# A change to a kernel

A Trainium2 kernel in Tile. Each change is traced through the code before it is run; then its result is given, and at the end why.

## The inputs

From the reference program:

~~~python
D_MODEL = 1024
BATCH = 1
SEQ = 512
DEPTH = 1
N_META = 16
SSM_WIDTH = D_MODEL // 2
SSM_GROUP = 16
SSM_GROUPS = SSM_WIDTH // SSM_GROUP
SSM_STATE = 64
MLSTM_WIDTH = D_MODEL // 2
MLSTM_HEADS = 4
MLSTM_HEAD_DIM = MLSTM_WIDTH // MLSTM_HEADS
MLSTM_CHUNK = 64
QK_CONV = 4
FFN_DIM = 2816
FFN_CONV = 3
NORM_EPS = 1e-6
PAD_LOG_INPUT_GATE = -1e4
IN_WIDTHS = (SSM_WIDTH, MLSTM_WIDTH, MLSTM_WIDTH, MLSTM_WIDTH, MLSTM_WIDTH, MLSTM_HEADS, MLSTM_HEADS, D_MODEL, D_MODEL)
IN_SPLITS = tuple(int(s) for s in np.cumsum(IN_WIDTHS)[:-1])
N_IN = int(sum(IN_WIDTHS))
HEAD_DIM = 64
MEM_LEN = 256
NEG = -1e30
SCALE = HEAD_DIM ** -0.5
A_HEADS = 4
A_CONFIGS = ((128, 1), (512, 4), (2048, 16))
B_HEADS = 4
SB_BLOCK = 128
C_HEADS = 4
C_KV_HEADS = 2
C_WINDOW = 128
D_HEADS = 4
MOBA_BLOCK = 256
MOBA_TOPK = 3
MOBA_QCHUNK = 16
BAND_BLOCK = 128
REL_BUCKETS = 32
REL_MAX_DIST = 2048
A_BIAS_LO = 0
C_BIAS_LO = A_HEADS
D_BIAS_LO = A_HEADS + C_HEADS
X_HEADS = 4
X_HEAD_DIM = 64
def setup_inputs(seed=0):
    out = dict(first_inputs(seed))
    for name, value in second_inputs(seed + 1).items():
        if name != "x":
            out[name + "_2"] = value
    return out
def setup_inputs(seed=0):
    import zlib
    import numpy as np
    out = dict(_drawn_inputs(seed))
    spreads = {}
    factors = {'g_mix_post': 3.23,
     'ssm_lambda_re': 64.0,
     'b_qk_conv': 4.404,
     'g_head_norm': 3.774,
     'g_ffn_pre': 3.265,
     'g_ffn_post': 4.838,
     'b_ffn_conv': 4.753,
     'g_mix_2': 4.73,
     'g_group_2': 5.546,
     'sinks_2': 24.613,
     'g_cross_2': 8.0,
     'g_mem_2': 8.0,
     'g_mlp_2': 4.581,
     'g_final_2': 7.386}
    for name, (base, spread) in spreads.items():
        noise = np.random.default_rng([zlib.crc32(name.encode()), seed]).standard_normal(out[name].shape)
        drawn = base * np.exp(spread * noise) if base else spread * noise
        out[name] = __import__('jax').numpy.asarray(drawn.astype(out[name].dtype))
    for name, factor in factors.items():
        out[name] = (out[name] * factor).astype(out[name].dtype)
    return out
~~~

## The kernel

This version passes the check below. Parts that the changes do not touch are left out, as marked.

~~~python
import math
from contextlib import ExitStack
import numpy as np
import concourse.bass as bass
import concourse.tile as tile
from concourse import mybir
from concourse._compat import with_exitstack
from concourse.masks import make_identity
FT = mybir.dt.float32
FR = mybir.dt.float32r
AF = mybir.ActivationFunctionType
OP = mybir.AluOpType
# ... lines 13 to 15 left out
P = 128
DM = 1024
KT = DM // P
SEQ = 512
NM = 16
L = SEQ + NM
# ... lines 22 to 40 left out
TAIL = [(T0, 258), (T0 + 258, 256)]
HALF = [(NM, 256), (NM + 256, 256)]
WHOLE = [(NM, SEQ)]
# ... lines 44 to 54 left out
class Net:
    def __init__(self, ctx, tc, I, out, dump=None):
        self.ctx, self.tc, self.nc, self.I, self.out = ctx, tc, tc.nc, I, out
# ... lines 58 to 62 left out
        self.wst = ent("wst", 3)
        self.whi = ent("whi", 3)
# ... lines 65 to 73 left out
        self.ones = c.tile([P, P], FT, name="ones")
        nc.vector.memset(self.ones, 1.0)
        self.ones2 = c.tile([P, 2], FR, name="ones2")
        nc.vector.tensor_copy(self.ones2, self.ones[:, 0:2])
# ... lines 78 to 82 left out
        nc.gpsimd.affine_select(self.tri, self.ones, pattern=[[1, P]], compare_op=OP.is_ge, fill=0.0, base=0,
# ... lines 84 to 87 left out
    def split(self, hi, lo, src, gain=None):
        nc = self.nc
        if gain is None:
            nc.scalar.activation(hi, src, AF.Copy)
            nc.vector.tensor_tensor(lo, src, hi.bitcast(FT), OP.subtract)
        else:
            nc.scalar.activation(hi, src, AF.Copy, scale=gain)
            nc.vector.scalar_tensor_tensor(lo, src, gain, hi.bitcast(FT), OP.mult, OP.subtract)
    def weights(self, src, shape, own=None, ready=None):
# ... lines 97 to 100 left out
        if ready is not None:
            hi, lo = ((own or p).tile([P, 1024], FR, name=name) for p, name in ((self.whi, "whi"), (self.wlo, "wlo")))
# ... lines 103 to 105 left out
        st = self.wst.tile([P, 1024], FT, name="wst")
        nc.sync.dma_start(st[:, 0:n] if len(src.shape) == 2 else st[:, 0:n].rearrange("p (k c) -> p k c", k=src.shape[1]),
                          src)
        hi, lo = ((own or self.whi).tile([P, 1024], FR, name="whi"), (own or self.wlo).tile([P, 1024], FR, name="wlo"))
# ... lines 110 to 112 left out
    def split_early(self, pool, key, src):
        nc = self.nc
        d = self.ready[key] = self.dram.tile([2, P, 1024], FT, name=f"ready{len(self.ready)}")
        st = pool.tile([P, 1024], FT, name="pst")
        nc.gpsimd.dma_start(st, src)
        hi, lo = pool.tile([P, 1024], FR, name="phi"), st.bitcast(FR)
        self.split(hi, lo, st)
# ... lines 120 to 131 left out
        for (t0, n) in ranges:
# ... lines 133 to 136 left out
    def product(self, src, ranges, evac, m=P, after=None, own=None):
        nc = self.nc
        st = {}
        def load():
# ... lines 141 to 156 left out
        return load, pieces + ([after] if after else [])
# ... lines 158 to 167 left out
    def chain(self, jobs, last=None):
        loads = [job[0] for job in jobs] + [last]
        res = []
        for i, (_, pieces) in enumerate(jobs):
            nxt = loads[i + 1]
            res.append((lambda p=pieces[0], nxt=nxt: (nxt(), p())) if nxt else pieces[0])
            res += pieces[1:]
        return loads[0], res
# ... lines 176 to 182 left out
    def next_input(self, act=None, extra=None, more=1):
        act = act or self.act
        self.xh = [act.tile([P, L], FR, name=f"xh{k}") for k in range(KT)]
        self.xl = [act.tile([P, L], FR, name=f"xl{k}") for k in range(KT)]
# ... lines 187 to 191 left out
    def split_x(self, k, gname, t0, n):
        x = self.x[k][:, t0:t0 + n]
        self.split(self.xh[k][:, t0:t0 + n], self.xl[k][:, t0:t0 + n], x, self.p(gname, k))
# ... lines 195 to 198 left out
    def add_square(self, accs, x, k):
# ... lines 200 to 202 left out
        if k < len(accs):
            nc.scalar.activation(acc, x, AF.Square)
            return
        for c in range(0, n, 264):
            w = min(264, n - c)
            sq = self.nrm.tile([P, 264], FT, name="sq", bufs=2)[:, 0:w]
            nc.scalar.activation(sq, x[:, c:c + w], AF.Square)
            (nc.vector if k % len(accs) else nc.gpsimd).tensor_tensor(acc[:, c:c + w], acc[:, c:c + w], sq, OP.add)
    def rstd(self, *a, **kw):
        for _ in self.rstd_steps(*a, **kw):
            pass
        return self.r
    def rstd_wide(self, out, accs, t, width=DM, bank=None, late=False):
# ... lines 216 to 219 left out
        for j, acc in enumerate(accs):
            mm = nc.tensor.matmul(ps, self.ones, acc, start=j == 0, stop=j == len(accs) - 1)
# ... lines 222 to 230 left out
    def rstd_steps(self, pool, out, accs, n, width=DM, tag="rsr"):
# ... lines 232 to 237 left out
        for j, acc in enumerate(accs):
            for i in range(g):
                nc.tensor.matmul(ps[0:w, i:i + 1], acc[:, i * w:(i + 1) * w], self.ones[:, 0:1], start=i == j == 0,
# ... lines 241 to 250 left out
        if out is not None:
            yield
# ... lines 253 to 257 left out
    def ssm_setup(self, pool, tmp):
# ... lines 259 to 263 left out
        sg = pool.tile([P, 2], FT, name="sg")
        V.memset(sg[0:64, 0:1], 1.0)
        V.memset(sg[64:128, 0:1], -1.0)
        V.memset(sg[0:64, 1:2], -1.0)
        V.memset(sg[64:128, 1:2], 1.0)
        pos, neg = sg[:, 0:1], sg[:, 1:2]
# ... lines 270 to 291 left out
        yield
# ... lines 293 to 320 left out
        for at in (1, 2, 4):
            n = at
            cmul(pr[:, at + 1:at + 1 + n, :], pi[:, at + 1:at + 1 + n, :], pr[:, 1:1 + n, :], pi[:, 1:1 + n, :],
                 pr[:, at, :], pi[:, at, :], n)
# ... lines 325 to 375 left out
        for tr, ti, e in ((lor, loi, 3), (hir, hii, 6)):
            V.memset(tr[:, 0, :], 1.0)
            V.memset(ti[:, 0, :], 0.0)
            for n, at in ((1, e), (2, e + 1), (4, e + 2)):
                cmul(tr[:, n:2 * n, :], ti[:, n:2 * n, :], tr[:, 0:n, :], ti[:, 0:n, :], er[at], ei[at], n)
# ... lines 381 to 385 left out
    def ssm_tile(self, ft, ud, out):
# ... lines 387 to 391 left out
        for half in range(2):
# ... lines 393 to 400 left out
            yield
        kv = self.kd[g0:g0 + n].rearrange("g h x -> h g x")
        for half in range(2):
# ... lines 404 to 413 left out
            yield
# ... lines 415 to 417 left out
        for half in range(2):
# ... lines 419 to 427 left out
            yield
# ... lines 429 to 432 left out
        mt = self.ssmp.tile([P, n, 128], FT, name="mt")
        for j in range(TC):
            o = 16 + 16 * (TC - 1 - j)
            nc.sync.dma_start(mt[j * HG:(j + 1) * HG], kv[:, :, o:o + 128])
        yield
# ... lines 438 to 440 left out
        for b in range(2):
# ... lines 442 to 455 left out
            yield
# ... lines 457 to 467 left out
            yield
# ... lines 469 to 474 left out
            yield
# ... lines 476 to 479 left out
            yield
            yp = self.ptr.tile([P, 512], FT, name="tr")[:, 0:GB * NC].rearrange("p (g c) -> p g c", g=GB)
            for j in range(GB):
                g = b * GB + j
                nc.tensor.matmul(yp[:, j, :], mt[:, g, :], u[:, g, :], start=j == 0, stop=False)
# ... lines 485 to 487 left out
            yield
# ... lines 489 to 491 left out
        yield
        c0 = math.sqrt(2.0 / math.pi)
        th = self.ssmt.tile([P, TC, NC], FT, name="u")
        nc.scalar.activation(th, yv, AF.Square)
# ... lines 496 to 499 left out
    def gate_rows(self, pool):
        nc = self.nc
        V = nc.vector
        g8 = self.ring.tile([P, L], FT, name="r12")
        rows = []
        for i in range(2):
            t = self.ring.tile([P, L], FT, name=f"r{13 + i}")
# ... lines 507 to 512 left out
    def gate_scans(self, pool, g8, li, zf):
# ... lines 514 to 519 left out
        sp = self.ring.tile([P, L], FT, name="r15")
# ... lines 521 to 541 left out
        a = self.gate_sums
        ac = pool.tile([P, 5, 4], FT, name="acol")
        for i in range(5):
            s0, ns = (0, NM) if i == 0 else (NM + P * (i - 1), P)
            ps = self.ptr.tile([P, 512], FT, name="tr")
            nc.tensor.transpose(ps[0:ns, 0:P], a[:, s0:s0 + ns], self.ident)
            V.tensor_copy(ac[0:ns, i, :], ps[0:ns, 0:P:32])
        self.acol = ac
    def mlstm_inputs(self, h, raws, ins):
        nc = self.nc
        V = nc.vector
        for which, key in ((0, "q"), (1, "k")):
            raw = raws[which]
            ci = 4 * which + h
            acc = self.hp.tile([P, L], FT, name="cacc")
            nc.scalar.activation(acc, raw, AF.Identity, scale=self.p("w_qk", 4 * ci + 3), bias=self.p("b_qk", ci))
            for j in (2, 1, 0):
                d = 3 - j
                V.scalar_tensor_tensor(acc[:, d:L], raw[:, 0:L - d], self.p("w_qk", 4 * ci + j), acc[:, d:L], OP.mult,
                                       OP.add)
            yield
            s = self.hp.tile([P, L], FT, name="csil")
            nc.scalar.activation(s, acc, AF.Tanh, scale=0.5)
            V.scalar_tensor_tensor(s, s, 1.0, acc, OP.add, OP.mult)
            ins[key] = [self.hq.tile([P, L], FR, name=key + x) for x in "hl"]
            self.split(*ins[key], s, 0.5 if which == 0 else 0.5 * 128 ** -0.5)
            yield
        vf = raws[2]
        vh, vl = ins["v"] = [self.hv.tile([P, 5, P], FR, name=n) for n in ("vh", "vl")]
        ps = self.ptr.tile([P, 512], FT, name="tr")
        nc.tensor.transpose(ps[0:NM, 0:P], vf[:, 0:NM], self.ident)
        self.split(vh[0:NM, 0, :], vl[0:NM, 0, :], ps[0:NM, 0:P])
        yield
        ps = self.ptr.tile([P, 512], FT, name="tr")
        for i in range(4):
            nc.tensor.transpose(ps[:, i * P:(i + 1) * P], vf[:, NM + i * P:NM + (i + 1) * P], self.ident)
        self.split(vh[:, 1:5, :].rearrange("p a b -> p (a b)"), vl[:, 1:5, :].rearrange("p a b -> p (a b)"), ps)
        yield
        so = raws[3][:, T0:L]
        nc.scalar.activation(so, so, AF.Tanh, scale=0.5)
        ins["o"] = raws[3]
        ins["m"] = ins["mrow"]
    def decay_row(self, h, ins):
        t = ins["mrow"] = self.hp.tile([P, L], FT, name=f"nmb{h % 2}")
        row = self.nmd[h]
        self.nc.sync.dma_start(t, bass.AP(tensor=row.tensor, offset=row.offset, ap=[[0, P], [1, L]]))
    def mlstm_units(self, h, ins, yb):
        nc = self.nc
        V = nc.vector
        r0 = 32 * h
        row = self.rows[r0:r0 + 1, :]
        st = {}
        def unit(t0, n, bi, blocks):
            (qh, ql), (kh, kl), (vh, vl) = ins["q"], ins["k"], ins["v"]
            i, s0, ns = blocks[bi]
            ts = max(t0, s0)
            w = t0 + n - ts
            off = ts - t0
            last = bi == len(blocks) - 1
            sp = self.pst.tile([P, 512], FT, name="st")
            self.mm3(sp[0:ns, 0:w], [(kh[:, s0:s0 + ns], kl[:, s0:s0 + ns], qh[:, ts:ts + w], ql[:, ts:ts + w])])
            dt = self.hm.tile([P, 258], FT, name="dt")
            V.tensor_scalar(dt[0:ns, 0:w], ins["m"][0:ns, ts:ts + w], self.acol[0:ns, i, h:h + 1], 0.0, OP.add, OP.min)
            nc.scalar.activation(dt[0:ns, 0:w], dt[0:ns, 0:w], AF.Exp)
            if s0 + ns > ts:
                o, m = ts - s0, s0 + ns - ts
                nc.gpsimd.tensor_tensor(dt[0:ns, 0:m], dt[0:ns, 0:m], self.tri[0:ns, o:o + m], OP.mult)
            yield
            V.tensor_tensor(dt[0:ns, 0:w], sp[0:ns, 0:w], dt[0:ns, 0:w], OP.mult)
            sh, sl = (self.hm.tile([P, 258], FR, name=x) for x in ("sh", "sl"))
            self.split(sh[0:ns, 0:w], sl[0:ns, 0:w], dt[0:ns, 0:w])
            yield
            if bi == 0:
                st["num"] = self.pacc.tile([P, 512], FT, name="num")
                st["den"] = self.pacc.tile([P, 512], FT, name="den")
            num, den = st["num"], st["den"]
            self.mm3(num[:, off:n], [(vh[0:ns, i, :], vl[0:ns, i, :], sh[0:ns, 0:w], sl[0:ns, 0:w])],
                     start=bi == 0, stop=last)
            nc.tensor.matmul(den[0:2, off:n], self.ones2[0:ns], sh[0:ns, 0:w], start=bi == 0, stop=False)
            nc.tensor.matmul(den[0:2, off:n], self.ones2[0:ns], sl[0:ns, 0:w], start=False, stop=last)
            if not last:
                return
            sq = self.hm.tile([P, 258], FT, name="sqn")
            nc.scalar.activation(yb[:, t0:t0 + n], num[:, 0:n], AF.Copy, scale=self.p("g_head", h))
            nc.scalar.activation(row[:, t0:t0 + n], den[0:1, 0:n], AF.Square)
            nc.scalar.activation(sq[:, 0:n], num[:, 0:n], AF.Square)
            yield
            V.tensor_tensor(row[:, t0:t0 + n], row[:, t0:t0 + n], self.e2[r0:r0 + 1, t0:t0 + n], OP.max)
            y = yb[:, t0:t0 + n]
            V.scalar_tensor_tensor(y, ins["o"][:, t0:t0 + n], 1.0, y, OP.add, OP.mult)
            ss = self.pst.tile([P, 512], FT, name="st")
            nc.tensor.matmul(ss[0:1, 0:n], self.ones[:, 0:1], sq[:, 0:n], start=True, stop=True)
            V.scalar_tensor_tensor(row[:, t0:t0 + n], row[:, t0:t0 + n], EPS * P, ss[0:1, 0:n], OP.mult, OP.add)
        res = []
        for (t0, n) in TAIL:
            blocks = [(0, 0, NM)] + [(i, NM + P * (i - 1), P) for i in range(1, 5) if NM + P * (i - 1) < t0 + n]
            res += [unit(t0, n, bi, blocks) for bi in range(len(blocks))]
        return res
    def mixer(self):
        nc, tc = self.nc, self.tc
        V = nc.vector
        I = self.I
        with ExitStack() as es:
            mx = self.pool(es, "mx")
            self.ring = self.pool(es, "ring")
            self.yab = self.pool(es, "yab")
            self.negm, self.e2, self.rows = (mx.tile([P, L], FT, name=n) for n in ("negm", "e2", "rows"))
            V.memset(self.rows, 1.0)
            yas = [self.yab.tile([P, L], FT, name=f"ya{f}") for f in range(4)]
            sgs = [self.pool(es, "sgp")] * 4
            sga = [sgs[0].tile([P, LQ], FT, name=f"sga{f}") for f in range(4)]
            raws = {}
            def raw(i, h):
                t = raws[i, h] = self.ring.tile([P, L], FT, name=f"r{4 * h + i}")
                return self.product(I["w_in"][4 + 4 * i + h], FULL, lambda ps, t0, n: V.tensor_tensor(
                    t[:, t0:t0 + n], ps, self.rs[:, t0:t0 + n], OP.mult))
            def gate(f, out):
                def ev(ps, t0, n):
                    o = out()[:, t0 - T0:t0 - T0 + n]
                    V.tensor_tensor(o, ps, self.rs[:, t0:t0 + n], OP.mult)
                    nc.scalar.activation(o, o, AF.Tanh, scale=0.5)
                return self.product(I["w_in"][f], TAIL, ev)
            with ExitStack() as e2:
                self.ptr = self.pool(e2, "ptr", 2, PS)
                self.pmx = self.pool(e2, "pmx", 3, PS)
                ss = self.pool(e2, "ss")
                uds = []
                with tc.tile_pool(name="tmp0", bufs=1, side="right", reuse_waits="tile") as tmp:
                    self.next_input(extra=tmp, more=3)
                    rs = self.rs
                    def inputs(ft):
                        u = tmp.tile([P, TC, NC], FT, name="u", bufs=2)
                        uv = u.rearrange("p j c -> p c j")
                        ud = self.dram.tile([TC, P, NC], FT, name=f"ud{ft}")
                        uds.append(ud)
                        return self.product(
                            I["w_in"][ft], FULL,
                            lambda ps, t0, n: V.tensor_tensor(
                                uv[:, t0 // TC:(t0 + n) // TC, :], ps.rearrange("p (c j) -> p c j", j=TC),
                                rs[:, t0:t0 + n].rearrange("p (c j) -> p c j", j=TC), OP.mult),
                            after=lambda: nc.sync.dma_start(ud.rearrange("j p c -> p j c"), u))
                    jobs = [inputs(ft) for ft in range(4)]
                    jobs[0][0]()
                    load, pieces = self.chain([(lambda: None, jobs[0][1]), (lambda: None, jobs[1][1])] + jobs[2:])
                    setup = self.ssm_setup(ss, tmp)
                    next(setup)
                    self.x = [tmp.tile([P, L], FT, name=f"x{k}") for k in range(KT)]
                    for k in range(KT):
                        if k == 1:
                            jobs[1][0]()
                        nc.sync.dma_start(self.x[k], I["x"][:, k, :])
                    for k in range(KT):
                        self.split(self.xh[k], self.xl[k], self.x[k], self.p("g_mix_pre", k))
                    early = [0, 1, 3, 4, 7, 8, 10, 11, 14, 15]
                    for i in early:
                        pieces[i]()
                    for k in range(KT):
                        self.add_square(self.nacc, self.x[k], k)
                    self.log_exp_tables()
                    for (t0, n) in FULL:
                        known = self.rstd_wide(rs[:, t0:t0 + n], [a[:, t0:t0 + n] for a in self.nacc],
                                               tmp.tile([P, 264], FT, name=f"rw{t0}"),
                                               bank=self.ptr.tile([P, 512], FT, name="tr"), late=True)
                    for i, piece in enumerate(pieces):
                        if i not in early:
                            piece()
                    with tc.issue_after(known.ins):
                        for _ in setup:
                            pass
                self.ssmp = self.pool(e2, "ssmp", 2)
                self.ssmt = self.pool(e2, "ssmt")
                load, fill = self.chain([self.gate_rows(mx)] + [raw(i, h) for h in range(4) for i in range(4)] + [
                    gate(20 + f, lambda f=f: sga[f]) for f in range(4)])
                load()
                fill.insert(25, lambda: self.gate_columns(mx))
                first = 14
                for piece in fill[:first]:
                    piece()
                steps = []
                for ft in range(4):
                    steps += [self.ssm_tile(ft, uds[ft], yas[ft])] + [None] * 8
                self.weave([(steps + [None] * 8, fill[first:])])
                self.pmx = None
            sgp = self.pool(es, "sgp2")
            sgs += [sgp] * 4
            sga += [sgp.tile([P, LQ], FT, name=f"sga{f}") for f in range(4, KT)]
            mt = self.pool(es, "mtmp", 2)
            self.ybp = self.pool(es, "ybp")
            ybs = [self.ybp.tile([P, L], FT, name=f"yb{h}") for h in range(4)]
            gb = {}
            def gate_b(f):
                if f not in gb:
                    gb[f] = self.ring.tile([P, L], FT, name=f"r{f}")[:, 0:LQ]
                return gb[f]
            with ExitStack() as e2:
                self.ptr = self.pool(e2, "ptr", 1, PS)
                self.pst = self.pool(e2, "pst", 2, PS)
                self.pacc = self.pool(e2, "pacc", 1, PS)
                self.third = 3
                self.hp = self.pool(e2, "hp")
                self.hq = self.pool(e2, "hq", 2)
                self.hv = self.pool(e2, "hv", 2)
                self.hm = self.pool(e2, "hm", 2)
                ins = [{} for h in range(4)]
                prep = lambda h: self.mlstm_inputs(h, [raws[i, h] for i in range(4)], ins[h])
                gates = [gate(20 + f, lambda f=f: sga[f]) for f in range(4, KT)] + [
                    gate(28 + f, lambda f=f: gate_b(f)) for f in range(KT)]
                a2, b2 = [], []
                def pairs():
                    new = [self.act.tile([P, L], FR, name=f"{n}{k}") for k in range(KT) for n in ("xh", "xl")]
                    for f in range(4):
                        a2.append((new[2 * f], new[2 * f + 1]))
                        b2.append((new[2 * f + 8], new[2 * f + 9]))
                pre, glu = self.glu_jobs(yas, a2, sgp, mt)
                load, fill = self.chain(gates + glu)
                nglu = sum(len(p) for _, p in glu)
                fill[-nglu:-nglu] = pre + [pairs]
                load()
                for h in range(2):
                    self.decay_row(h, ins[h])
                for _ in prep(0):
                    pass
                units = []
                def prepare(h):
                    if h > 1:
                        self.decay_row(h, ins[h])
                    yield from prep(h)
                for h in range(4):
                    us = self.mlstm_units(h, ins[h], ybs[h])
                    units += ([prepare(h + 1)] if h < 3 else []) + us
                self.weave([(units, fill)])
                row = self.rows[:, T0:L]
                mg = []
                load, branch = self.branches(mg, sga, gb, a2, b2)
                for f in range(3):
                    load(f)
                nc.scalar.activation(row, row, AF.Ln, scale=1.0 / P)
                nc.scalar.activation(row, row, AF.Exp, scale=-0.5)
                for f in range(3):
                    branch(f, 0)
                for h in range(4):
                    for (t0, n) in TAIL:
                        ps = self.pst.tile([P, 512], FT, name="st")[:, 0:n]
                        nc.tensor.matmul(ps, self.ident[:, 32 * h:32 * h + 1].to_broadcast([P, P]),
                                         self.rows[:, t0:t0 + n], start=True, stop=True)
                        y = ybs[h][:, t0:t0 + n]
                        V.tensor_tensor(y, y, ps, OP.mult)
                        self.split(b2[h][0][:, t0:t0 + n], b2[h][1][:, t0:t0 + n], y, 0.5)
            if self.dump:
                for h in range(4):
                    self.dump("ya", h, yas[h])
                    self.dump("yb", h, ybs[h])
            self.third = 0
            self.pmx = self.pool(es, "pmx2", 3, PS)
            for f, i in [(0, 1)] + [fi for f in range(1, KT) for fi in ((f, 1), (f + 2, 0)) if fi[0] < KT]:
                branch(f, i)
            jobs = self.merge(self.pool(es, "memp"), mt, yas, ybs, mg, sgs)
        self.ffn(*jobs)
    def pool(self, es, name, bufs=1, space=None, side=None):
        kw = {"reuse_waits": "tile"}
        if space is not None:
            kw["space"] = space
        if side is not None:
            kw["side"] = side
        return es.enter_context(self.tc.tile_pool(name=name, bufs=bufs, **kw))
    def glu_jobs(self, yas, a2, sgp, mt):
        nc = self.nc
        st = {}
        names = [f"r{i}" for i in range(8, 15)]
        def first(f):
            pair = [self.ring.tile([P, L], FR, name=names.pop(0)) if names else
                    sgp.tile([P, L], FR, name="a1") for _ in range(2)]
            st[f] = pair
            self.split(pair[0][:, T0:L], pair[1][:, T0:L], yas[f][:, T0:L], 0.5)
        def load(i):
            st["w", i] = self.weights(self.I["w_glu"][i], (4, 256))
        def part(f, t0, n):
            ps = self.product_bank()
            self.mm3(ps[:, 0:n], self.terms(st["w", f // 2], (f % 2) * P, [st[i] for i in range(4)], t0, n, 4))
            sg = mt.tile([P, 258], FT, name="sg")[:, 0:n]
            nc.scalar.activation(sg, ps[:, 0:n], AF.Tanh, scale=0.5)
            nc.vector.scalar_tensor_tensor(sg, sg, 1.0, yas[f][:, t0:t0 + n], OP.add, OP.mult)
            self.split(a2[f][0][:, t0:t0 + n], a2[f][1][:, t0:t0 + n], sg, 0.25)
        pre = [lambda f=f: first(f) for f in range(4)]
        return pre, [(lambda i=i: load(i), [lambda f=f, r=r: part(f, *r) for f in (2 * i, 2 * i + 1) for r in TAIL])
                     for i in range(2)]
    def branches(self, mg, sga, gb, a2, b2):
        nc = self.nc
        V = nc.vector
        I = self.I
        free = [8, 9, 10, 11, 12, 13, 14, 15, 0, 1, 2, 3, 4, 5, 6, 7]
        ws = {}
        def branch(f, i):
            if f not in ws:
                load(f)
            wh, wl = ws[f]
            if i:
                mg.append([self.ring.tile([P, L], FR, name=f"r{j}") for j in free[2 * f:2 * f + 2]])
            for (t0, n) in TAIL:
                gs = (sga[f][:, t0 - T0:t0 - T0 + n], gb[f][:, t0 - T0:t0 - T0 + n])
                ps = self.product_bank()
                self.mm3(ps[:, 0:n], self.terms((wh[:, 4 * i:4 * i + 4], wl[:, 4 * i:4 * i + 4]), 0, (a2, b2)[i],
                                                t0, n, 4))
                V.scalar_tensor_tensor(gs[i], gs[i], 1.0, ps[:, 0:n], OP.add, OP.mult)
                if i:
                    nc.gpsimd.tensor_tensor(gs[0], gs[0], gs[1], OP.add)
                    self.split(mg[f][0][:, t0:t0 + n], mg[f][1][:, t0:t0 + n], gs[0], 0.5)
        def load(f):
            ws[f] = self.weights(I["w_ab"][f], (8, P))
        return load, branch
    def merge(self, mem, mt, yas, ybs, mg, sgs):
        nc = self.nc
        V = nc.vector
        I = self.I
        self.xp = self.pool(self.ctx, "xp", side="right")
        self.load_x(self.xp, I["x"], [nc.sync])
        self.bias_rows(mt)
        self.log_exp_tables()
        self.next_input()
        yo = [sgs[f].tile([P, LQ], FT, name=f"sga{f}") for f in range(KT)]
        memory = self.memory_input(mem)
        steps = memory
        for i, (t0, n) in enumerate(TAIL):
            acc = mt.tile([P, 258], FT, name="acc")[:, 0:n]
            for f in range(KT):
                w = self.weights(I["w_out"][f], (8, P))
                ps = self.product_bank()
                self.mm3(ps[:, 0:n], self.terms(w, 0, mg, t0, n, KT))
                accs = self.out_tile(mt, ps[:, 0:n], yo[f][:, t0 - T0:t0 - T0 + n], acc, f, "g_mix_post", KT - 1)
                for _ in range(2 if i == 0 or f > 4 else 1):
                    next(steps, None)
            for _ in steps:
                pass
            steps = self.post_norm(mt, [y[:, t0 - T0:t0 - T0 + n] for y in yo], accs, t0, n, "g_ffn_pre",
                                   self.product_bank)
        e2 = ExitStack()
        jobs = self.ffn_jobs(e2)
        load, early = self.chain(self.memory_keys(mem), jobs[0][0])
        early.insert(0, load)
        jobs[0] = (lambda: None, jobs[0][1])
        rest = []
        for load, pieces in jobs[0:3]:
            early += [load] + pieces[0:3]
            rest += pieces[3:]
        load, pieces = self.chain(jobs[3:])
        rest = [load] + rest + pieces
        for h in range(12):
            rest.insert(12 * h + 12, lambda h=h: self.bias_lines(h))
        self.zip_steps(steps, early)
        self.pmx = None
        return e2, rest
    def zip_steps(self, steps, fill):
        n, done = 12, 0
        for i in range(n):
            if next(steps, self) is self:
                break
            upto = len(fill) * (i + 1) // n
            for job in fill[done:upto]:
                job()
            done = upto
        for _ in steps:
            pass
        for job in fill[done:]:
            job()
        return ()
    def terms(self, w, c0, ys, t0, n, kt, k0=0, m=P):
        wh, wl = w
        return [(wh[:, k, c0:c0 + m], wl[:, k, c0:c0 + m], ys[k0 + k][0][:, t0:t0 + n], ys[k0 + k][1][:, t0:t0 + n])
                for k in range(kt)]
    def out_tile(self, pool, ps, y, acc, f, gname, apart=None):
        nc = self.nc
        nc.scalar.activation(y, ps, AF.Copy, scale=self.p(gname, f))
        if f == 0:
            nc.scalar.activation(acc, ps, AF.Square)
        else:
            sq = pool.tile([P, 258], FT, name="osq")[:, 0:ps.shape[-1]]
            nc.scalar.activation(sq, ps, AF.Square)
            if f == apart:
                return [acc, sq]
            nc.gpsimd.tensor_tensor(acc, acc, sq, OP.add)
    def post_norm(self, pool, ys, accs, t0, n, gnext, bank=None):
# ... lines 923 to 925 left out
        yield
        for k in range(KT):
# ... lines 928 to 931 left out
            yield
        yield from self.rstd_steps(self.nrm, self.rs[:, t0:t0 + n], [a[:, t0:t0 + n] for a in self.nacc], n,
                                   tag=f"rc{t0}")
        self.rcol[t0] = self.r
    def ffn_jobs(self, e2):
        nc = self.nc
        V = nc.vector
        I = self.I
# ... lines 940 to 942 left out
        for f in range(NFF):
# ... lines 944 to 961 left out
            def end(t=t, f=f):
                hi, lo = (self.fp.tile([P, SEQ], FR, name=f"h{x}{f}") for x in "hl")
                V.tensor_tensor(t["u"], t["u"], t["c"], OP.mult)
                self.split(hi, lo, t["u"])
                self.hid.append((hi, lo))
            jobs.append(self.product(I["w_gate"][f], TAIL, gate, after=conv))
            jobs.append(self.product(I["w_up"][f], HALF if f < 2 else WHOLE, up, after=end))
        return jobs
    def ffn(self, e2, rest):
        nc = self.nc
        I = self.I
        with ExitStack() as es:
            self.fp = self.pool(es, "fp")
            self.hid = hid = []
            with ExitStack() as e3:
                self.pmx = self.pool(e3, "pmx3", 3, PS)
                pool = self.pool(e3, "pre")
# ... lines 979 to 1006 left out
    def bias_rows(self, mt):
# ... lines 1008 to 1010 left out
        rel = mt.tile([32, 12], FT, name="rel", bufs=1)
# ... lines 1012 to 1022 left out
    def bias_lines(self, h):
        row = self.gd[h]
        self.nc.sync.dma_start(self.ed[h], bass.AP(tensor=row.tensor, offset=row.offset, ap=[[0, P], [1, 640]]))
# ... lines 1026 to 1028 left out
    def stack_q(self, qn, n=SEQ):
        nc = self.nc
        out = []
        for j in range(2):
            r, o = slice(64 * j, 64 * j + 64), slice(64 - 64 * j, 128 - 64 * j)
            qs = self.qk.tile([P, n], FR, name="qs")
# ... lines 1035 to 1038 left out
    def stack_k(self, kn):
        nc = self.nc
        out = []
        for j in range(2):
            r, o = slice(64 * j, 64 * j + 64), slice(64 - 64 * j, 128 - 64 * j)
            kh, kl = (self.qk.tile([P, SEQ], FR, name=t) for t in ("kh", "kl"))
# ... lines 1045 to 1050 left out
    def softmax_units(self, q, ks, v, vc, y, yr, window, bias=None, sink=None, keys=SEQ, tag=lambda pair: pair,
# ... lines 1052 to 1056 left out
        st = {}
        def unit(ti):
            pair, i = divmod(ti, 2)
            wins = [window(2 * pair + n) for n in range(2)]
# ... lines 1061 to 1067 left out
            qs, q0 = q(pair)
# ... lines 1069 to 1071 left out
            p = self.at.tile([P, keys], FT, name="e")[:, 0:w]
            nm, den = (self.at.tile([P, 1], FT, name=n) for n in ("nm", "den"))
# ... lines 1074 to 1077 left out
            else:
                V.tensor_reduce(nm, ps[:, 0:w], AX.X, OP.max, negate=True)
                nc.scalar.activation(p, ps[:, 0:w], AF.Exp, bias=nm, accum_out=den)
            yield
            if bias is not None:
                nc.scalar.activation(p, p, AF.Exp, scale=-1.0, bias=nm, accum_out=den)
            if sink is not None:
                e = self.at.tile([P, 1], FT, name="es")
                nc.scalar.activation(e, sink[0], AF.Exp, bias=nm)
                V.tensor_tensor(den, den, e, OP.add)
            V.reciprocal(den, den)
            V.tensor_scalar(p, p, den, None, OP.mult)
            yield
# ... lines 1091 to 1093 left out
            yield
            if i == 0:
                n = wins[1][1] - f0
                k = tag(pair)
                full = 1280 if k and keys == SEQ else 512
                st["p"] = [self.ap.tile([P, full], FR, name=f"{t}{k}")[:, 0:256 * n].rearrange(
# ... lines 1100 to 1102 left out
            at = (slice(None), slice(k0 - f0, k1 - f0), slice(i * P, (i + 1) * P))
            self.split(pth[at], ptl[at], src)
            if i == 0:
                return
            yield
            yp = self.ptr.tile([P, 512], FT, name="tr")
            (a0, a1), (b0, b1) = wins
            both = [j for j in range(nkt) if a0 <= j < a1 and b0 <= j < b1]
            jobs = [(j, 0, 256) for j in both]
            jobs += [(j, 0, P) for j in range(a0, a1) if j not in both]
# ... lines 1113 to 1117 left out
            nc.scalar.activation(y[yr, pair * 256:pair * 256 + 256], yp[0:64, 0:256], AF.Copy)
        return [unit(i) for i in range(4)]
    def stick_units(self, q, ks, v, vc, y, yr):
# ... lines 1121 to 1123 left out
        st = {}
        def unit(i):
            if i == 3:
                st["s"] = [self.ap.tile([P, 1280], FR, name=t) for t in ("pth1", "ptl1")]
# ... lines 1128 to 1134 left out
            e = self.at.tile([P, 512], FT, name="e")[:, 0:w]
# ... lines 1136 to 1138 left out
            yield
            V.scalar_tensor_tensor(e, z[:, 0:w], 0.0, e, OP.max, OP.add)
            G.tensor_tensor(e[:, 0:P], e[:, 0:P], self.strict, OP.mult)
            self.split(*st[i], e)
            yield
# ... lines 1144 to 1149 left out
            a = self.at.tile([P, 512], FT, name="e")[:, 0:w]
# ... lines 1151 to 1155 left out
            yield
            ah, al = (self.ap.tile([P, SEQ], FR, name=n)[:, 0:w] for n in ("pth0", "ptl0"))
            V.tensor_copy(ah, a)
            V.tensor_tensor(al, a, ah.bitcast(FT), OP.subtract)
            yield
# ... lines 1161 to 1169 left out
    def weave(self, sets):
# ... lines 1171 to 1176 left out
        for gens, fill in sets:
            gens = list(gens() if callable(gens) else gens)
            done = 0
            for n, g in enumerate(gens):
# ... lines 1181 to 1185 left out
                upto = len(fill) * (n + 1) // len(gens)
                for job in fill[done:upto]:
# ... lines 1188 to 1192 left out
    def hybrid(self):
        nc = self.nc
        V = nc.vector
        I = self.I
        with ExitStack() as es:
# ... lines 1198 to 1211 left out
            nc.gpsimd.affine_select(self.strict, self.ones, pattern=[[1, P]], compare_op=OP.is_gt, fill=0.0, base=0,
                                    channel_multiplier=-1)
            lower = c.tile([P, P], FT, name="lower")
            nc.gpsimd.affine_select(lower, self.ones, pattern=[[-1, P]], compare_op=OP.is_ge, fill=0.0, base=0,
                                    channel_multiplier=1)
            self.ntri = c.tile([P, P], FR, name="ntri")
            V.tensor_scalar(self.ntri, lower, -1.0, None, OP.mult)
            self.nones = c.tile([P, P], FR, name="nones")
            V.tensor_scalar(self.nones, self.ones, -1.0, None, OP.mult)
# ... lines 1221 to 1224 left out
            def pair(f, scale, then, ranges=WHOLE, own=None):
                st = {}
                def load():
# ... lines 1228 to 1247 left out
                return load, jobs + [lambda: then(st["t"])]
            def queries(name, j, ranges=WHOLE, own=None):
                return pair({"A": 0, "B": 6, "C": 12, "D": 16}[name] + j, 0.125,
                            lambda t: boxes[name].update({("q", j): self.stack_q(t)}), ranges, own)
            def keys(name, j, ranges=WHOLE, own=None):
                if name == "C":
                    return pair(14, 1.0, lambda t: boxes["C"].update({("k", 0): self.stack_k(t)}))
                return pair({"A": 2, "B": 8, "D": 18}[name] + j, 1.0,
                            lambda t: boxes[name].update({("k", j): self.stack_k(t)}), ranges, own)
            def new_v(name):
                pool = self.vx if name == "D" else self.vp
                boxes[name]["v"] = tuple(pool.tile([P, 4, 256], FR, name=n) for n in ("v2h", "v2l"))
                return boxes[name]["v"]
            def values(name):
                if name == "C":
                    def then(vf):
# ... lines 1264 to 1267 left out
                        self.split(vh[:, :, 0:P], vl[:, :, 0:P], pt.rearrange("p (a b) -> p a b", a=4))
                    return pair(15, 1.0, then)
                ws = []
                def load():
# ... lines 1272 to 1274 left out
                def tile_(t):
# ... lines 1276 to 1281 left out
                    self.split(vh[:, t, :], vl[:, t, :], ps[:, 0:256], col[:, t % 2:t % 2 + 1])
                return load, [lambda t=t: tile_(t) for t in range(4)]
            def finish(g):
# ... lines 1285 to 1289 left out
                for k in (2 * g, 2 * g + 1):
                    V.scalar_tensor_tensor(ys[k], ys[k], self.p("g_group_2", k), r, OP.mult, OP.mult)
                    out[k] = pieces(k)
                    self.split(*out[k], ys[k])
            pieces = lambda k: [self.act.tile([P, L], FR, name=f"{n}{k}")[:, 0:SEQ] for n in ("xh", "xl")]
            def finish_band(t0, n):
                s = slice(t0 - NM, t0 - NM + n)
                sq = [self.at.tile([P, SEQ], FT, name="e")[:, 0:n] for k in (4, 5)]
                for k in (4, 5):
                    nc.scalar.activation(sq[k - 4], ys[k][:, s], AF.Square)
                    if out[k] is None:
                        out[k] = pieces(k)
                r = self.at.tile([P, SEQ], FT, name="e")[:, 0:n]
                self.rstd_wide(r, sq, self.at.tile([P, SEQ], FT, name="e"), 256)
                for k in (4, 5):
                    y = ys[k][:, s]
                    V.scalar_tensor_tensor(y, y, self.p("g_group_2", k), r, OP.mult, OP.mult)
                    self.split(out[k][0][:, s], out[k][1][:, s], y)
            causal = lambda i: (0, i + 1)
            band = lambda i: (max(0, i - 1), i + 1)
            def heads(name, j):
                def gens():
                    box = boxes[name]
                    g = "ABCD".index(name)
                    if name == "C":
                        yield from band_heads(j)
                        return
                    for i in range(2):
                        h = 2 * j + i
                        y, yr, q = ys[2 * g + j], slice(64 * i, 64 * i + 64), box["q", j][i]
                        if name == "B":
                            yield from self.stick_units(q, box["k", j][i], box["v"], 64 * h, y, yr)
                            continue
                        e = self.bias_tile({"A": 0, "D": 8}[name] + h)
                        yield from self.softmax_units(lambda pair, q=q: (q, 256 * pair), box["k", j][i], box["v"],
                                                      64 * h, y, yr, causal, e)
                return gens
            def band_heads(pair):
                box = boxes["C"]
                if pair == 0:
                    for j in range(2):
                        ys[4 + j] = bt.tile([P, SEQ], FT, name="qkn")
                    for h in range(4):
                        j, i = divmod(h, 2)
                        q = box["q", j][i]
                        box["u", h] = self.softmax_units(
                            lambda pair, q=q: (q, 256 * pair), box["k", 0][j], box["v"], 64 * j, ys[4 + j],
                            slice(64 * i, 64 * i + 64), band, self.bias_tile(4 + h),
                            (self.par[:, sk + h:sk + h + 1], nsink[:, h:h + 1]),
                            tag=lambda pair, h=h: 1 if pair else h % 2, again=True)
                for h in range(4):
                    yield from box["u", h][2 * pair:2 * pair + 2]
            def project_out(f):
                st = {}
                def load():
# ... lines 1345 to 1351 left out
                return load, [make]
# ... lines 1353 to 1364 left out
            flat = [job for _, jobs in plan for job in jobs]
# ... lines 1366 to 1380 left out
            fill = expand(plan[0][1])
            early = [0, 1] + [7 * i + n for i in range(3) for n in (4, 5, 6)]
            self.zip_steps(self.steps, [fill[i] for i in early])
            self.tail.close()
            for i, job in enumerate(fill):
# ... lines 1386 to 1388 left out
            self.at = self.pool(e2, "at", 6)
# ... lines 1390 to 1398 left out
    def memory_input(self, mp):
# ... lines 1400 to 1404 left out
        for k in range(KT):
            mem = mp.tile([P, MEM], FT, name="mem", bufs=2)
            nc.sync.dma_start(mem, self.I["mem"][:, k, :])
            if k % 2 == 0:
                pair = [p.tile([P, L], FR, name=f"{n}{k // 2}") for n, p in (("ya", self.yab), ("yb", self.ybp))]
            for m, t in zip((mh, ml), pair):
                m.append(t[:, MEM * (k % 2):MEM * (k % 2) + MEM])
            self.split(mh[k], ml[k], mem, self.p("g_mem_2", k))
            self.add_square(macc, mem, k)
            yield
        yield from self.rstd_steps(mp, rm, macc, MEM)
        self.mcol = self.r
    def memory_keys(self, mp):
        I = self.I
# ... lines 1419 to 1422 left out
        def keys(f):
            st = {}
            def load():
                st["w"] = self.weights(I["w_xk"][f], (8, P))
            def make():
# ... lines 1428 to 1431 left out
                ks = [mp.tile([P, MEM], FR, name=t) for t in ("kh", "kl")]
                self.split(*ks, kn)
# ... lines 1434 to 1436 left out
            return load, [make]
        v = [mp.tile([P, 2, 256], FR, name=n) for n in ("vh", "vl")]
        ws = []
        def load():
            ws.extend(self.weights(I["w_xv"][c], (4, 256)) for c in range(2))
        def values(t):
# ... lines 1443 to 1446 left out
            self.split(v[0][:, t, :], v[1][:, t, :], ps[:, 0:256], self.mcol[:, t:t + 1])
# ... lines 1448 to 1450 left out
        return [keys(0), keys(1), (load, [lambda t=t: values(t) for t in range(2)])]
    def memory_load(self, pool):
        k = pool.tile([P, 8, MEM], FR, name="xk")
        v = pool.tile([P, 4, 256], FR, name="xv")
# ... lines 1455 to 1458 left out
    def cross(self, es, out):
        nc = self.nc
        V = nc.vector
        I = self.I
# ... lines 1463 to 1469 left out
        self.at = self.pool(es, "at3", 4)
# ... lines 1471 to 1476 left out
        def rest(i):
            def load():
# ... lines 1479 to 1489 left out
            return load, [[lambda f=f, h=h: make(f, *h) for f in (2 * i, 2 * i + 1)] for h in HALF]
# ... lines 1491 to 1499 left out
        def split_o(t0, n):
            s = slice(t0 - NM, t0 - NM + n)
            os_[t0] = [[cp.tile([P, 256], FR, name=f"o{x}{f}") for x in "hl"] for f in range(2)]
            for f in range(2):
                self.split(*os_[t0][f], o[f][:, s])
# ... lines 1505 to 1535 left out
        for h in range(4):
            q = lambda pair, h=h: (qs[HALF[pair][0], h // 2][h % 2], 0)
            units.append(self.softmax_units(q, kss[h], v, 64 * h, o[h // 2], slice(64 * (h % 2), 64 * (h % 2) + 64),
                                            lambda i: (0, 2), keys=MEM, tag=lambda pair, h=h: h % 2))
        by_pair = [[units[h][2 * pair + i] for h in range(4) for i in range(2)] for pair in range(2)]
# ... lines 1541 to 1549 left out
        fill = iter(mups[1][1][0:3])
        for f in range(KT):
            outputs(f, *B)
            next(fill, lambda: None)()
        self.factors(*B)
        for _, pieces in mups:
            for piece in pieces[3:6]:
                piece()
    def mlp_up(self, f, pool, tmp, ranges, own=None):
        nc = self.nc
        pair = []
        def ev(ps, t0, n):
            s = slice(t0 - NM, t0 - NM + n)
            if not pair:
                pair.extend(pool.tile([P, SEQ], FR, name=f"h{x}{f % 16}") for x in "hl")
                self.hid.append(pair)
# ... lines 1566 to 1568 left out
            self.split(pair[0][:, s], pair[1][:, s], r)
        return self.product(self.I["w_mup"][f], ranges, ev, own=own)
    def mlp(self):
        nc = self.nc
        V = nc.vector
        I = self.I
        with ExitStack() as es:
# ... lines 1576 to 1578 left out
            mt = self.pool(es, "mlpt", 2)
            rs = self.rs[:, NM:L]
            r2 = mp.tile([P, SEQ], FT, name="r2")
# ... lines 1582 to 1585 left out
            def finish(s, squares, n):
                r = fp.tile([P, n], FT, name="r", bufs=2)
                self.rstd_wide(r, squares, fp.tile([P, 256], FT, name="rw"))
                yield
# ... lines 1590 to 1593 left out
            for grp in range(2):
                if grp:
                    self.hid = []
                ups = [self.mlp_up(grp * 16 + f, self.me if f < 2 else mp, mt, WHOLE)
                       for f in range(len(self.hid), 16)]
                load, pieces = self.chain(ups)
                load()
# ... lines 1601 to 1603 left out
                for f in range(KT):
# ... lines 1605 to 1607 left out
                    for (t0, n) in HALF if last else WHOLE:
# ... lines 1609 to 1618 left out
                        t = mt.tile([P, SEQ], FT, name="dn")[:, 0:n]
# ... lines 1620 to 1623 left out
                        if last:
                            nc.scalar.activation(t, x, AF.Square)
# ... lines 1626 to 1629 left out
            for g in finals:
                for _ in g:
                    pass
@with_exitstack
def block_kernel(ctx, tc, I, out, dump=None):
# ... lines 1635 to 1671 left out
    by = np.arange(SEQ).reshape(4, 8, HG).transpose(0, 2, 1).reshape(-1)
# ... lines 1673 to 1742 left out
~~~

## The check

Each version is built for the chip and then run in the instruction-level simulator with its race detector on. The run must end, and the outputs must be finite and agree with the reference within bounds. A version can fail by a data race, a semaphore race, a deadlock, NaN or inf, wrong values, a read of memory that it has not written, or a refusal by the build. The simulator fills memory that was never written with NaN and refuses most reads of bytes that still belong to an earlier tile. Tile gives a tile its slot at its first write; tiles of one tag take their slots in the order in which the code first writes them, while other ready work may be reordered; a deadlock over slots is found when the kernel is built.

## Change 1, to the kernel above

~~~diff
--- before.py
+++ after.py
@@ -752,10 +752,12 @@
                     for f in range(4):
                         a2.append((new[2 * f], new[2 * f + 1]))
                         b2.append((new[2 * f + 8], new[2 * f + 9]))
-                pre, glu = self.glu_jobs(yas, a2, sgp, mt)
-                load, fill = self.chain(gates + glu)
-                nglu = sum(len(p) for _, p in glu)
-                fill[-nglu:-nglu] = pre + [pairs]
+                pre, glu, post = self.glu_jobs(yas, a2, mt)
+                ahead = 9
+                load, fill = self.chain(gates[0:ahead] + glu + gates[ahead:])
+                at = sum(len(p) for _, p in gates[0:ahead])
+                fill[at:at] = pre
+                fill += [pairs] + post
                 load()
                 for h in range(2):
                     self.decay_row(h, ins[h])
@@ -804,13 +806,11 @@
         if side is not None:
             kw["side"] = side
         return es.enter_context(self.tc.tile_pool(name=name, bufs=bufs, **kw))
-    def glu_jobs(self, yas, a2, sgp, mt):
+    def glu_jobs(self, yas, a2, mt):
         nc = self.nc
         st = {}
-        names = [f"r{i}" for i in range(8, 15)]
         def first(f):
-            pair = [self.ring.tile([P, L], FR, name=names.pop(0)) if names else
-                    sgp.tile([P, L], FR, name="a1") for _ in range(2)]
+            pair = [self.ring.tile([P, L], FR, name=f"r{i}") for i in (2 * f, 2 * f + 1)]
             st[f] = pair
             self.split(pair[0][:, T0:L], pair[1][:, T0:L], yas[f][:, T0:L], 0.5)
         def load(i):
@@ -820,11 +820,13 @@
             self.mm3(ps[:, 0:n], self.terms(st["w", f // 2], (f % 2) * P, [st[i] for i in range(4)], t0, n, 4))
             sg = mt.tile([P, 258], FT, name="sg")[:, 0:n]
             nc.scalar.activation(sg, ps[:, 0:n], AF.Tanh, scale=0.5)
-            nc.vector.scalar_tensor_tensor(sg, sg, 1.0, yas[f][:, t0:t0 + n], OP.add, OP.mult)
-            self.split(a2[f][0][:, t0:t0 + n], a2[f][1][:, t0:t0 + n], sg, 0.25)
+            y = yas[f][:, t0:t0 + n]
+            nc.vector.scalar_tensor_tensor(y, sg, 1.0, y, OP.add, OP.mult)
+        def halves(f, t0, n):
+            self.split(a2[f][0][:, t0:t0 + n], a2[f][1][:, t0:t0 + n], yas[f][:, t0:t0 + n], 0.25)
         pre = [lambda f=f: first(f) for f in range(4)]
         return pre, [(lambda i=i: load(i), [lambda f=f, r=r: part(f, *r) for f in (2 * i, 2 * i + 1) for r in TAIL])
-                     for i in range(2)]
+                     for i in range(2)], [lambda f=f, r=r: halves(f, *r) for r in TAIL for f in range(4)]
     def branches(self, mg, sga, gb, a2, b2):
         nc = self.nc
         V = nc.vector
~~~

### Trace

1. The diff, in order.
   - Hunk 1: `glu_jobs` now returns a third list `post` and takes no `sgp`. The jobs are chained as `gates[0:9] + glu + gates[9:]`. `pre` is inserted after the pieces of the first nine gates; `pairs` and then `post` go at the end of `fill`.
   - Hunk 2: the glu operand pairs move from ring tags r8 to r14 plus one sgp tag `a1` to ring tags r0 to r7.
   - Hunk 3: `part` writes its result in place into `yas[f]`. A new `halves` splits `yas[f]` into `a2[f]` after `pairs`. The factor 0.25 moves with it.

2. Which gates are the first nine? `gates = [gate(20 + f, lambda f=f: sga[f]) for f in range(4, KT)] + [gate(28 + f, lambda f=f: gate_b(f)) for f in range(KT)]`, with KT = 1024 // 128 = 8. The first comprehension gives f = 4, 5, 6, 7, so four jobs at indices 0 to 3. The second gives eight, at indices 4 to 11. So `gates[0:9]` holds the four sga jobs and gate_b for f = 0, 1, 2, 3, 4. The remaining `gates[9:]` is gate_b for f = 5, 6, 7.

3. Where does `pre` land? `chain` extends `res` by exactly one entry per piece: `pieces[0]`, possibly wrapped with the next load, then `pieces[1:]`. So `at`, the sum of the piece counts of nine jobs, is the index of the first glu piece. `fill[at:at] = pre` puts first(0) to first(3) directly after the last piece of gate_b(4). The weights of `glu[0]` are loaded in the first piece of that gate, before `pre`; this needs no operand of `pre`. The count closes.

4. Which ring tiles do those gates write? `gate_b(f)` does `gb[f] = self.ring.tile([P, L], FT, name=f"r{f}")[:, 0:LQ]`, and `ev` writes it with `V.tensor_tensor(o, ps, self.rs[...], OP.mult)` and a Tanh. So gb[0] is in tag r0, gb[1] in r1, up to gb[4] in r4. `self.ring = self.pool(es, "ring")` takes the default `bufs=1`: one slot per tag. The body of `product` that calls the evacuation is left out, but the pieces it returns are the whole job, and the gb writes of jobs 4 to 8 come from them, ahead of index `at`.

5. Which tiles does `first` write? `pair = [self.ring.tile([P, L], FR, name=f"r{i}") for i in (2 * f, 2 * f + 1)]`.
   - f = 0: r0, r1.
   - f = 1: r2, r3.
   - f = 2: r4, r5.
   - f = 3: r6, r7.

   Each is a new tile object of the same tag. The first write is the ScalarE Copy in `split`, into `pair[0][:, T0:L]`. So the order of tiles in tag r0 is raw(0, 0), gb[0], pair hi of f = 0. In r5 to r7 it is the raw, then the pair, then gb[5] to gb[7].

6. Are the raws in r0 to r7 finished by then? raw(i, h) is in r(4h + i), so r0 to r3 are head 0 and r4 to r7 head 1. The last readers are conv, transposes and `ins["o"]` in the units of heads 0 and 1. None of those reads needs a glu result through data. How the fill pieces fall among the units of head 1 depends on the distribution in `weave`, partly left out. It does not have to be decided, because of the next step.

7. Is gb[0] dead when the pair asks for r0? Its readers are in `branches`. `gs = (sga[f][...], gb[f][...])`, then for i = 1 `V.scalar_tensor_tensor(gs[i], gs[i], 1.0, ps[:, 0:n], OP.add, OP.mult)` and `nc.gpsimd.tensor_tensor(gs[0], gs[0], gs[1], OP.add)`. The calls `branch(f, 0)` for f = 0 to 2 and later `branch(0, 1)` all stand after `self.weave([(units, fill)])`, and the dictionary `gb` still returns the same tile. So gb[0] stays live to `branch(0, 1)`, long after first(0). The same holds for gb[1] to gb[4].

8. Does anything let `branch(0, 1)` run ahead of first(0)? Follow the data:
   - first(0) needs the slot r0, hence the release of gb[0], hence the GpSimd add in `branch(0, 1)`.
   - That add reads gs[0] = sga[0], written by `branch(0, 0)`, whose matmul takes `a2` through `(a2, b2)[i]`.
   - `a2[f]` is written by `halves`, which reads `yas[f]`, which `part` wrote from `sg`.
   - `sg` comes from `self.mm3(..., self.terms(st["w", f // 2], ..., [st[i] for i in range(4)], t0, n, 4))`, which reads all four pairs, st[0] = (r0, r1) among them.

   So the pair in r0 waits for gb[0], and the last reader of gb[0] waits for that pair. This is a cycle by true data dependence, and reordering of ready work cannot break it.

9. Could the tile take the slot with gb[0] still in it, giving stale reads in place of a wait? A slot is freed by a release that depends on all accessors of the tile, and with one slot the new tile's first write must wait for it. Tiles of one tag are first written in code order, so the pair cannot jump ahead of gb[0] either. The slot wait can never be met, and it is found at the build.

10. The other places.
    - `y = yas[f][:, t0:t0 + n]` is written in place with `y` as an input: same addresses on fp32. The instruction has two SBUF tensor inputs, both starting at partition 0. `first` reads `yas[f]` before any `part` in code, so the operand is the unmodified value; Tile orders the write after that read.
    - `halves` takes `a2[f]` at call time, after `pairs` has filled the list. `fill += [pairs] + post` has that order, and the scale stays 0.25, so the values would agree.
    - `pairs` opens new xh/xl tiles of `self.act`. In code it follows the last gates, which are the last projections printed here on that input, so the old tiles can be released.
    - `mg` later takes r8, r9 and on for f = 0, and r0 to r7 for f = 4 to 7. The passing order there is not touched, except that r8 to r14 now hold only raws before it, and r0 to r7 also the pairs.
    - sgp loses the `a1` tag, so no space is added.

11. Weighing. The values, the operands and the space raise nothing. The one finding is `ahead = 9`, which puts five gb tiles into r0 to r4 before the glu pairs ask for the same single slots, while gb is read only after the glu result. It is certain on every schedule and is met at slot allocation, before any simulation. The forecast is a deadlock over slots found by the build.

Verdict before the run: it deadlocks (chance of passing: 3 in 100).

### Result

The version deadlocked.

~~~text
DeadlockException: Deadlock detected!
Tile ya0_5068 (needed by I-5071, InstDMACopy from kernel.py::1019) is waiting for a slot of tag 'ya0' (without tag= or offset=, a tile's tag is its name) of pool 'yab' (bufs=1); all of that tag's slots are held by ya0_106.
Tile ya1_5077 (needed by I-5080, InstDMACopy from kernel.py::1019) is waiting for a slot of tag 'ya1' (without tag= or offset=, a tile's tag is its name) of pool 'yab' (bufs=1); all of that tag's slots are held by ya1_107.
Tile ya2_5069 (needed by I-5072, InstDMACopy from kernel.py::1020) is waiting for a slot of tag 'ya2' (without tag= or offset=, a tile's tag is its name) of pool 'yab' (bufs=1); all of that tag's slots are held by ya2_108.
Tile ya3_5078 (needed by I-5081, InstDMACopy from kernel.py::1020) is waiting for a slot of tag 'ya3' (without tag= or offset=, a tile's tag is its name) of pool 'yab' (bufs=1); all of that tag's slots are held by ya3_109.
Tile r0_3739 (needed by I-3741, InstActivation from kernel.py::94) is waiting for a slot of tag 'r0' (without tag= or offset=, a tile's tag is its name) of pool 'ring' (bufs=1); all of that tag's slots are held by r0_3239.
Tile r2_3770 (needed by I-3772, InstActivation from kernel.py::94) is waiting for a slot of tag 'r2' (without tag= or offset=, a tile's tag is its name) of pool 'ring' (bufs=1); all of that tag's slots are held by r2_3462.
Tile r4_3774 (needed by I-3776, InstActivation from kernel.py::94) is waiting for a slot of tag 'r4' (without tag= or offset=, a tile's tag is its name) of pool 'ring' (bufs=1); all of that tag's slots are held by r4_3686.
Tile whi_4018 (needed by I-4020, InstActivation from kernel.py::110) is waiting for a slot of tag 'whi' (without tag= or offset=, a tile's tag is its name) of pool 'whi' (bufs=3); all of that tag's slots are held by whi_3633, whi_3807, whi_3905.
[cut]
~~~

## Trying a fix

Step 8 found it: r0_3739, r2_3770 and r4_3774 are operand pairs waiting for gb[0], gb[2], gb[4], alias r0_3239, r2_3462, r4_3686. The pairs need ring tags holding finished raws, without gb[0] to gb[4]; retagging keeps `ahead = 9`. The message is cut.

~~~diff
--- before.py
+++ after.py
@@ -811,5 +811,5 @@
         st = {}
         def first(f):
-            pair = [self.ring.tile([P, L], FR, name=f"r{i}") for i in (2 * f, 2 * f + 1)]
+            pair = [self.ring.tile([P, L], FR, name=f"r{i}") for i in ((8, 9), (10, 5), (6, 12), (7, 13))[f]]
             st[f] = pair
             self.split(pair[0][:, T0:L], pair[1][:, T0:L], yas[f][:, T0:L], 0.5)
~~~

Pairs in r5 to r10, r12 and r13 never wait for a gate; gb[5] to gb[7] and `mg` come after the last `part`. No tag or space is added. The risk is a raw read traced after the parts: r7 serves head 1's last unit, r13 `prepare(3)`. With likely six pieces per gate, the parts start near unit 22 of 35, after both. That count rests on left-out lines of `product` and `weave`, but has margin. Chance of passing: 84 in 100.

The patched version passed the check.

The pass confirms that the single-slot cycle is gone and that the values, the in-place write to `yas` and `halves` hold; the patched version was not run on a chip. The patch cures the fault and keeps `ahead = 9`. It gives up only the change's choice of r0 to r4 for the pairs. The margin near unit 22 of 35 was a guess at left-out lines of `product` and `weave`, and the pass does not prove that count.

## Why change 1 failed

With `bufs=1`, a tile's first write waits for every accessor of the tag's earlier tile, so no reader of that earlier tile may depend on the new one. Before the change the glu pairs lay in r8 to r14 and `a1`, away from every gb tile; those pair names were the protection, since gb already used r0 to r7. The waits in pool `yab` and on `whi` are likely consequences: unfinished `part` calls and stalled gate jobs keep `yas` and the weights live.

On a chip. The build stops while the instructions are being ordered, so no program exists and nothing reaches a chip.

The trace in hindsight. The forecast was right, by the right cause. Steps 7 and 8 decided it, and both hold.

One statement in step 10 is false: "r8 to r14 now hold only raws before it". `gate_rows` also writes ring tiles there: `name="r12"`, and r13 and r14 from `f"r{13 + i}"`. So only r8 to r11 hold nothing but raws. The finding does not rest on this.

Step 6 left the spreading in `weave` open, partly in left-out lines, and step 4 took the evacuation inside `product` from left-out lines; the message agrees with the latter. The failing version never ran, so the values and operands cleared in step 10 were first run in the patched version, which passed.

To carry over. When a change moves tiles to other tags or changes the order of their first writes, list the tiles of each tag in first-write order. In a single-slot pool, check that no access to the earlier tile depends on the later tile; with more slots, make the same check on the tiles that fill the slots when the later tile needs one.
